# A change to a kernel

A Trainium2 kernel in Tile. Each change is traced through the code before it is run; then its result is given, and at the end why.

## The inputs

From the reference program:

~~~python
D_MODEL = 1024
BATCH = 1
SEQ = 128
DEPTH = 2
DEC_BATCH = 1
DEC_SEQ = 256
PAST_LEN = 128
GRID_W = 64
ROPE_THETA = 10000.0
EPS = 1e-6
Q_BLOCK = 128
N_MOD = 9
D_FF = 2816
DA_HEADS = 6
DA_QK = 32
DA_V = 2 * DA_QK
DA_WIDTH = DA_HEADS * DA_V
MLA_HEADS = 6
MLA_Q_RANK = 256
MLA_KV_RANK = 128
MLA_NOPE = 64
MLA_ROPE = 32
MLA_V = 64
MLA_WIDTH = MLA_HEADS * MLA_V
S5_WIDTH = D_MODEL - DA_WIDTH - MLA_WIDTH
S5_CH = 16
S5_GROUPS = S5_WIDTH // S5_CH
S5_STATE = 64
MIX_WIDTH = DA_WIDTH + MLA_WIDTH + S5_WIDTH
IN_SIZES = (DA_HEADS * 2 * DA_QK, DA_HEADS * 2 * DA_QK, DA_WIDTH, MLA_Q_RANK, MLA_KV_RANK, MLA_ROPE, S5_WIDTH)
IN_COLS = 3 * DA_WIDTH + MLA_Q_RANK + MLA_KV_RANK + MLA_ROPE + S5_WIDTH
kernel_name = 'hybrid_dit_diffattn_mla_s5_step'
F32 = jnp.float32
~~~

The reference program's inputs, by name, type and shape:

~~~text
x_prompt: float32 [1, 128, 1024]
x_sample: float32 [1, 256, 1024]
cache_diff_k: float32 [1, 2, 128, 6, 64]
cache_diff_v: float32 [1, 2, 128, 6, 64]
cache_mla_ckv: float32 [1, 2, 128, 128]
cache_mla_kpe: float32 [1, 2, 128, 32]
state_s5_re: float32 [1, 2, 2, 16, 64]
state_s5_im: float32 [1, 2, 2, 16, 64]
c: float32 [1, 1024]
c_ctx: float32 [1024]
w_ada: float32 [2, 1024, 9216]
b_ada: float32 [2, 9216]
norm_w: float32 [2, 3, 1024]
ffn_w_in: float32 [2, 2, 1024, 5632]
ffn_w_out: float32 [2, 2, 2816, 1024]
w_in: float32 [2, 1024, 1824]
diff_lambda: float32 [2, 4, 32]
diff_subln_w: float32 [2, 64]
mla_q_norm_w: float32 [2, 256]
mla_w_q_up: float32 [2, 256, 576]
mla_kv_norm_w: float32 [2, 128]
mla_w_kv_up: float32 [2, 128, 768]
s5_a_re: float32 [2, 2, 16, 64]
s5_a_im: float32 [2, 2, 16, 64]
s5_log_step: float32 [2, 2, 16]
s5_b_re: float32 [2, 2, 16, 64, 16]
s5_b_im: float32 [2, 2, 16, 64, 16]
s5_c_re: float32 [2, 2, 16, 16, 64]
s5_c_im: float32 [2, 2, 16, 16, 64]
s5_d: float32 [2, 16, 16]
s5_w_glu: float32 [2, 256, 256]
s5_b_glu: float32 [2, 256]
w_out: float32 [2, 1024, 1024]
final_norm_w: float32 [1024]
~~~

## The kernel

This version passes the check below. Parts that the changes do not touch are left out, as marked.

~~~python
import math
from contextlib import ExitStack
import numpy as np
import concourse.bass as bass
import concourse.tile as tile
from concourse import mybir
from concourse._compat import with_exitstack
F32 = mybir.dt.float32
FR = mybir.dt.float32r
I32 = mybir.dt.int32
AF = mybir.ActivationFunctionType
ALU = mybir.AluOpType
AX = mybir.AxisListType
D = 1024
NS = 256
NP = 128
NT = NS + NP
DEPTH = 2
NB = D // 128
DFF = 2816
NJ = DFF // 128
QUARTERS = ((0, 6), (6, 6), (12, 5), (17, 5))
HEADS = 6
EPS = 1e-6
GW = 64
NCH = NT // 8
RAWB, SPB = 3, 2
# ... lines 28 to 36 stand in the diff
    out, o = {}, 0
    for name, n in spec:
        out[name] = (o, o + n)
# ... lines 40 to 45 stand in the diff
    d = {}
    x = np.concatenate([a['x_sample'][0], a['x_prompt'][0]], 0)
    d['xT'] = x.reshape(NT, NB, 128).transpose(2, 1, 0).reshape(128, NB * NT)
    w = a['w_ada']
# ... lines 50 to 55 stand in the diff
        s = m.shape[:-1]
        return np.moveaxis(m.reshape(s + (8, 2, 16)), -2, -3).reshape(s + (256,))
    w = a['w_in']
    u = perm_cols(w[..., 1568:1824])
    q, k, v = (w[..., 384 * i:384 * i + 384].reshape(2, D, 3, 128) for i in range(3))
    cols = [u] + [m for b in range(3) for m in (q[:, :, b], k[:, :, b])]
    cols += [v[:, :, 0], v[:, :, 1], v[:, :, 2], w[..., 1408:1536], w[..., 1152:1408], w[..., 1472:1568]]
    w = np.concatenate(cols, -1).reshape(2, 8, 128, 1888)
    wa = w[..., :1792].reshape(2, 8, 128, WIN_PAIRS, 256).transpose(0, 2, 3, 1, 4).reshape(2, 128, 14336)
    wb = w[..., 1792:].transpose(0, 2, 1, 3).reshape(2, 128, 768)
    d['win'] = np.concatenate([wa, wb], -1)
    w = a['w_out']
    wc = np.moveaxis(perm_cols(np.moveaxis(w[:, 768:], 1, -1)), -1, 1)
    w = np.concatenate([w[:, :768], wc], 1)
    d['wout'] = w.reshape(2, 8, 128, 4, 256).transpose(0, 3, 2, 1, 4).reshape(2, 4, 128, 2048)
    qu = a['mla_w_q_up'].reshape(2, 2, 128, 576).transpose(0, 2, 1, 3).reshape(2, 128, 1152)
    kv = a['mla_w_kv_up'].reshape(2, 128, HEADS, 2, 64).transpose(0, 1, 3, 2, 4).reshape(2, 128, 768)
    gl = perm_cols(a['s5_w_glu'])
    gl = perm_cols(gl.transpose(0, 2, 1)).transpose(0, 2, 1)
    gl = gl.reshape(2, 2, 128, 256).transpose(0, 2, 1, 3).reshape(2, 128, 512)
    d['wsm'] = np.concatenate([qu, kv, gl], -1)
    def bmat(m):
        return m.reshape(2, 2, 8, 2, 64, 16).transpose(0, 3, 4, 1, 2, 5).reshape(2, 128, 256)
    def cmat(m):
        return m.reshape(2, 2, 8, 2, 16, 64).transpose(0, 3, 5, 1, 2, 4).reshape(2, 128, 256)
# ... lines 81 to 86 stand in the diff
    small = {
        'a_re': gstate(a['s5_a_re']), 'a_im': gstate(a['s5_a_im']), 'lstep': gstate(np.ascontiguousarray(ls)),
        'h0': h0,
        'b_ada': a['b_ada'].reshape(144, 128).T, 'nw': a['norm_w'].reshape(48, 128).T,
        'fnw': a['final_norm_w'].reshape(8, 128).T, 'qnw': a['mla_q_norm_w'].reshape(4, 128).T,
# ... lines 92 to 97 stand in the diff
    d['lam'] = np.broadcast_to(a['diff_lambda'].reshape(1, 256), (128, 256))
    d['kc'] = a['cache_diff_k'][0].reshape(2, 128, 3, 128).transpose(0, 3, 2, 1).reshape(2, 128, 384)
    d['vc'] = a['cache_diff_v'][0].reshape(2, 128, 384)
    d['ckvc'] = a['cache_mla_ckv'][0].transpose(0, 2, 1)
    d['kpec'] = a['cache_mla_kpe'][0].transpose(0, 2, 1)
    t = np.arange(NS)
    inv = np.float32(10000.0) ** (-np.arange(8, dtype=np.float32) / np.float32(8))
    cs, sn = [], []
    for pos in (t // GW, t % GW):
        ang = pos.astype(np.float32)[:, None] * inv[None, :]
        c, s = np.cos(ang), np.sin(ang)
        cs += [c, c]
# ... lines 110 to 116 stand in the diff
        'ident': np.eye(128, dtype=np.float32), 'cos': cs.reshape(128, 64),
        'sin': sn.reshape(128, 64),
        'mask16': (p[:, None] % 16 == np.arange(16)[None]).astype(np.float32),
        'hsum': (p[:, None] // 64 == np.arange(32)[None]).astype(np.float32) / np.float32(64),
        'hsel': (p[None] // 64 == p[:, None] % 32).astype(np.float32),
        'perm': (p[:, None] == (p[None] ^ 8)).astype(np.float32),
        'cosF': np.concatenate([pc] * 4, 0), 'sinF': np.concatenate([ps] * 4, 0),
    }
    d['const'] = np.concatenate([const[n] for n, _ in _CONST], 1)
    return {k: np.ascontiguousarray(v, dtype=np.float32) for k, v in d.items()}
_OUTS = {'yT': (128, NB * NT), 'ndk': (2, 128, 384), 'ndv': (2, 128, 384), 'nckv': (2, 128, 128),
         'nkpe': (2, 32, 128), 'ns5': (2, 128, 32)}
def _unlayout(o):
    y = o['yT'].reshape(128, NB, NT).transpose(2, 1, 0).reshape(NT, D)
    s5 = o['ns5'].reshape(2, 2, 64, 2, 2, 8).transpose(3, 0, 4, 5, 1, 2).reshape(2, 1, 2, 2, 16, 64)
    c = np.ascontiguousarray
    return (c(y[NS:][None]), c(y[:NS][None]), c(o['ndk'].reshape(2, 128, 3, 128).transpose(0, 3, 2, 1).reshape(1, 2, 128, 6, 64)),
            c(o['ndv'].reshape(1, 2, 128, 6, 64)), c(o['nckv'].transpose(0, 2, 1)[None]),
            c(o['nkpe'].transpose(0, 2, 1)[None]), c(s5[0]), c(s5[1]))
@with_exitstack
def trunk(ctx, tc, I, O):
    nc = tc.nc
    V, S, G, T = nc.vector, nc.scalar, nc.gpsimd, nc.tensor
    cst = ctx.enter_context(tc.tile_pool(name="cst", bufs=1))
    wp = ctx.enter_context(tc.tile_pool(name="wp", bufs=3))
    sp = ctx.enter_context(tc.tile_pool(name="sp", bufs=1))
    dr = ctx.enter_context(tc.tile_pool(name="dr", bufs=2, space=bass.MemoryType.DRAM))
    psp = ctx.enter_context(tc.tile_pool(name="psp", bufs=7, space=bass.MemoryType.PSUM))
# ... lines 145 to 153 stand in the diff
    cosT = co[:, CO['cos'][0]:CO['cos'][1]].rearrange("p (t e) -> p t e", t=2)
    sinT = co[:, CO['sin'][0]:CO['sin'][1]].rearrange("p (t e) -> p t e", t=2)
    perm = co[:, CO['perm'][0]:CO['perm'][1]]
    cosF = co[:, CO['cosF'][0]:CO['cosF'][1]]
    sinF = co[:, CO['sinF'][0]:CO['sinF'][1]]
# ... lines 159 to 165 stand in the diff
    V.memset(lsum[:, 1], 1.0 / 256)
    epst = cst.tile([128, 1], F32, name="epst")
    V.memset(epst, EPS)
    def tt(out, a, b, op, eng=None):
        return (eng or V).tensor_tensor(out, a, b, op=op)
    def mul(out, a, b, eng=None):
        return tt(out, a, b, ALU.mult, eng)
    def add(out, a, b, eng=None):
        return tt(out, a, b, ALU.add, eng)
    def sub(out, a, b, eng=None):
        return tt(out, a, b, ALU.subtract, eng)
    def ts(out, a, s1, s2=None, op0=ALU.mult, op1=ALU.add):
        if s2 is None:
            V.tensor_scalar(out, a, s1, None, op0=op0)
        else:
            V.tensor_scalar(out, a, s1, s2, op0=op0, op1=op1)
    def stt(out, a, s, b, op0, op1):
        V.scalar_tensor_tensor(out, a, s, b, op0=op0, op1=op1)
    def act(out, a, f, **k):
        S.activation(out, a, f, **k)
    def mm3(out, whi, wlo, xhi, xlo, first, last):
        T.matmul(out, whi, xhi, start=first, stop=False)
        T.matmul(out, whi, xlo, start=False, stop=False)
        T.matmul(out, wlo, xhi, start=False, stop=last)
    def load(src, n=2048):
        raw = wp.tile([128, 2048], F32, tag="raw", name="raw", bufs=RAWB)
        nc.sync.dma_start(raw[:, :n], src)
        return raw
    def split(view, k, n):
        hi = wp.tile([128, 1024], FR, tag="whi", name="whi", bufs=SPB)
        lo = wp.tile([128, 1024], FR, tag="wlo", name="wlo", bufs=SPB)
        h = hi[:, :k * n].rearrange("p (k n) -> p k n", k=k)
        l = lo[:, :k * n].rearrange("p (k n) -> p k n", k=k)
# ... lines 199 to 204 stand in the diff
    first_steps = set()
    def fill(n=1):
        for _ in range(n):
            if fillers:
                fillers.pop(0)()
    conds = cst.tile([128, 8, 32], F32, name="conds")
    V.memset(conds, 0.0)
    act(conds[:, :, 0:2], SMV('cond').rearrange("p (k c) -> p k c", c=2), AF.Silu)
    adaT = [cst.tile([128, 72, 2], F32, name=f"adaT{l}") for l in range(DEPTH)]
    bada = SMV('b_ada').rearrange("p (l b) -> p l b", l=2)
    def ada_steps(l, g):
        w = 512 if g < 4 else 256
        units = 8 if g < 4 else 4
        st = {}
        def unit(u):
            raw = load(I['wada'][l, g * 8 + u])
            if u == 0:
                st['ps'] = psp.tile([128, 512], F32, tag="ada", name="adaps", bufs=1)
            ps = st['ps']
            for kk in range(8 // units):
                k = u * (8 // units) + kk
                for q in range(4):
                    c0 = kk * 1024 + q * w
                    T.matmul(ps[32 * q:32 * q + 32, 0:w], conds[:, k, :], raw[:, c0:c0 + w],
                             start=(k == 0), stop=(k == 7))
            if u == units - 1:
                ad = sp.tile([128, 512], F32, tag="ad", name="ad")
                act(ad[:, :w], ps[:, :w], AF.Copy)
                pt = bank("adapt")
                nch = w // 128
                for c in range(nch):
                    T.transpose(pt[:, c * 128:(c + 1) * 128], ad[:, c * 128:(c + 1) * 128], ident)
                b0 = g * 16
                pv = pt[:, 0:nch * 128].rearrange("p (c q x) -> p q c x", c=nch, q=4)[:, :, :, 0:2]
                ov = adaT[l][:, b0:b0 + 4 * nch, :].rearrange("p (q c) x -> p q c x", c=nch)
                bv = bada[:, l, b0:b0 + 4 * nch].rearrange("p (q c) -> p q c", c=nch)
                for q in range(4):
                    add(ov[:, q], pv[:, q], bv[:, q, :, None].broadcast_to([128, nch, 2]))
        return [lambda u=u: unit(u) for u in range(units)]
    def mods(l, i):
        s = cst.tile([128, 8, 2], F32, name=f"mod{l}{i}")
        nw = SMV('nw').rearrange("p (l i k) -> p l i k", l=2, i=3)[:, l, i, :]
        stt(s, adaT[l][:, (3 * i + 1) * 8:(3 * i + 1) * 8 + 8, :], 1.0, nw[:, :, None].broadcast_to([128, 8, 2]),
            ALU.add, ALU.mult)
        return s, adaT[l][:, 3 * i * 8:3 * i * 8 + 8, :]
    def gates(l, i):
        g = adaT[l][:, (3 * i + 2) * 8:(3 * i + 2) * 8 + 8, :]
        if i == 1:
            return g
        h = cst.tile([128, 8, 2], F32, name=f"gate{l}{i}")
        ts(h, g, 0.5)
        return h
    xT = cst.tile([128, NB, NT], F32, name="xTt")
    CR = ((0, 0, NS), (1, NS, NT))
    def new_h():
        return [[sp.tile([128, NT + 2], FR, tag=f"h{x}{k}", name=f"h{x}{k}") for k in range(NB)] for x in "hl"]
    class Norm:
        def __init__(self):
            self.acc = sp.tile([128, NT], F32, tag="acc", name="acc")
        def block(self, k):
            if k == 0:
                act(self.acc, xT[:, 0, :], AF.Square)
            else:
# ... lines 268 to 277 stand in the diff
        act(a, v, AF.Sqrt, bias=epst[:p])
        r = sp.tile([128, n], F32, tag="sq", name="rs_r", bufs=2)[:p]
        V.reciprocal(r, a)
        stt(a, v, EPS, r, ALU.add, ALU.mult)
        stt(a, a, -0.5, r, ALU.mult, ALU.mult)
        out = sp.tile([128, n], F32, tag=tag, name="rs_out", bufs=2)[:p]
        stt(out, a, 1.5, r, ALU.add, ALU.mult)
        return out
    def ffn_h_block(h, s, sh, k):
        hh, hl = h[0][k], h[1][k]
        for c, a, b in CR:
            act(hh[:, a:b], xT[:, k, a:b], AF.Copy, scale=s[:, k, c:c + 1])
            stt(hl[:, a:b], xT[:, k, a:b], s[:, k, c:c + 1], hh[:, a:b], ALU.mult, ALU.subtract)
        G.tensor_copy(hh[:, NT:NT + 2], sh[:, k, :])
        sub(hl[:, NT:NT + 2], sh[:, k, :], hh[:, NT:NT + 2], G)
    def x_update(ps, m2, g):
        for h in range(2):
            m = 2 * m2 + h
            for c, a, b in CR:
                stt(xT[:, m, a:b], ps[h][:, a:b], g[:, m, c:c + 1], xT[:, m, a:b], ALU.mult, ALU.add)
# ... lines 298 to 304 stand in the diff
            hq = {}
            def new_quarter(q):
                hq[q] = (fp.tile([128, 6, NT], FR, tag="hidh", name="hidh", bufs=2),
                         fp.tile([128, 6, NT], FR, tag="hidl", name="hidl", bufs=2))
            st = {}
            def up_post(j, ps):
                q = [n for n, (a, c) in enumerate(QUARTERS) if a <= j < a + c][0]
                if q not in hq:
                    new_quarter(q)
                dh, dl = hq[q]
                jj = j - QUARTERS[q][0]
                if 'R' not in st:
                    st['R'] = norm.rstd()
                R = st['R']
                bb = fp.tile([128, 2, 2], F32, tag="bb", name="bb", bufs=2)
                t = fp.tile([128, 2, NT], F32, tag="t", name="t")
                for z in (1, 0):
                    V.tensor_copy(bb[:, z], ps[z][:, NT:NT + 2])
                    mul(t[:, z], ps[z][:, 0:NT], R)
                sl = fp.tile([128, NT], F32, tag="sl", name="sl", bufs=2)
                for c, a, b in CR:
                    act(sl[:, a:b], t[:, 1, a:b], AF.Silu, bias=bb[:, 1, c:c + 1])
                    stt(sl[:, a:b], t[:, 0, a:b], bb[:, 0, c:c + 1], sl[:, a:b], ALU.add, ALU.mult)
                act(dh[:, jj, :], sl, AF.Copy)
                st['last'] = sub(dl[:, jj, :], sl, dh[:, jj, :])
            def up_weights(j):
                raw = load(I['wfi'][l, i, j]).rearrange("p (k z n) -> p k z n", k=8, z=2)
                return [split(raw[:, :, z, :], 8, 128) for z in range(2)]
            def up(j):
                w = up_weights(j)
                ps = [bank("up"), bank("up")]
# ... lines 336 to 339 left out
                up_post(j, ps)
            def up_first():
                ws = [up_weights(j) for j in range(1)]
                pss = [[bank("up"), bank("up")] for _ in range(1)]
                for k in range(NB):
                    for w, ps in zip(ws, pss):
                        for z in range(2):
                            mm3(ps[z][:, :NT + 2], w[z][0][:, k, :], w[z][1][:, k, :], hh[k], hl[k],
                                k == 0, k == NB - 1)
                for j in range(1):
                    up_post(j, pss[j])
            def down(q, m2):
                j0, n = QUARTERS[q]
                raw = load(I['wfo'][l, i, m2, :, j0 * 256:(j0 + n) * 256], n * 256)
                raw = raw[:, :n * 256].rearrange("p (k z n) -> p k z n", k=n, z=2)
                ps = [bank("down"), bank("down")]
                dh, dl = hq[q]
                for z in range(2):
                    w = split(raw[:, :, z, :], n, 128)
                    for k in range(n):
                        mm3(ps[z][:, :NT], w[0][:, k, :], w[1][:, k, :], dh[:, k, :], dl[:, k, :],
                            k == 0, k == n - 1)
                g = gate()
                x_update(ps, m2, g)
                if q == 3:
                    after(2 * m2)
                    after(2 * m2 + 1)
                fill_after()
            def fill_after():
                if fillers and fillers[0] in first_steps:
                    with tc.issue_after(st['last'].ins):
# ... lines 371 to 378 stand in the diff
            for q in range(4):
                for m2 in range(4):
                    down(q, m2)
                if q + 2 < 4:
                    j0, n = QUARTERS[q + 2]
                    for j in range(j0, j0 + n):
                        up(j)
                        fill_after()
            while any(f in prepset for f in fillers):
                fill_after()
# ... lines 389 to 396 stand in the diff
        ts(xc, x, -87.0, 88.0, ALU.max, ALU.min)
        ts(kf, xc, 1.0 / math.log(2.0), MAGIC, ALU.mult, ALU.add)
        ts(kf, kf, MAGIC, None, ALU.subtract)
        ts(pw, kf, 127.0, 8388608.0, ALU.add, ALU.mult)
        stt(r, kf, -LN2H, xc, ALU.mult, ALU.add)
        stt(r, kf, -LN2L, r, ALU.mult, ALU.add)
        ts(p, r, 1.0 / 5040)
        for f in (720, 120, 24, 6, 2, 1):
            stt(p, p, 1.0 / f, r, ALU.add, ALU.mult)
        stt(out, p, 1.0, pw.bitcast(F32), ALU.add, ALU.mult)
    def vsin(out, th, n, shift):
        kf, r = tmp(n), tmp(n)
        ts(kf, th, 1.0 / (2 * math.pi), 0.25 if shift else 0.0)
        ts(kf, kf, MAGIC, None, ALU.add)
        ts(kf, kf, MAGIC, None, ALU.subtract)
        stt(r, kf, -PI2[0], th, ALU.mult, ALU.add)
        stt(r, kf, -PI2[1], r, ALU.mult, ALU.add)
        stt(r, kf, -PI2[2], r, ALU.mult, ALU.add)
        if shift:
            ts(r, r, math.pi / 2, None, ALU.add)
        ts(r, r, 3.1415925, -3.1415925, ALU.min, ALU.max)
        act(out, r, AF.Sin)
    def cmul(ore, oim, ar, ai, br, bi, m, n=None):
# ... lines 420 to 423 left out
        sub(ore, m[0], m[1])
        add(oim, m[2], m[3])
    lamv = cst.tile([128, 2], F32, name="lamv")
    lbr = cst.tile([128, 32], F32, name="lbr")
    lbi = cst.tile([128, 32], F32, name="lbi")
    cor = cst.tile([128, 32], F32, name="cor")
    coi = cst.tile([128, 32], F32, name="coi")
# ... lines 431 to 441 stand in the diff
        V.tensor_copy(ein[:, 0:32], SMV('lstep'))
        eo = tmp(36)
        vexp(eo, ein, 36)
        le = eo[:, 32:36].rearrange("p (l x) -> p l x", l=2)
        sub(lamv, le[:, :, 0], le[:, :, 1])
        for l in range(2):
            ts(lamv[:, l:l + 1], lamv[:, l:l + 1], 0.8 - 0.6 * math.exp(-0.3 * l), None, ALU.add)
        x, th, e, c, s_ = tmp(32), tmp(32), tmp(32), tmp(32), tmp(32)
        mul(x, SMV('a_re'), eo[:, 0:32])
        mul(th, SMV('a_im'), eo[:, 0:32])
# ... lines 452 to 456 left out
        m = [tmp(32) for _ in range(4)]
# ... lines 458 to 461 left out
        for _ in range(2):
            m = [tmp(32) for _ in range(4)]
            a, b = tmp(32), tmp(32)
# ... lines 465 to 467 left out
        d, n1, d2 = tmp(32), tmp(32), tmp(32)
        mul(d, SMV('a_re'), SMV('a_re'))
        mul(d2, SMV('a_im'), SMV('a_im'))
        add(d, d, d2)
# ... lines 472 to 483 left out
    def s5_prep(l, s5p):
        P = {'pool': s5p}
        c0 = 16 * l
        work = {}
        def powers():
            raw = cur['fp'].tile([128, 512], F32, tag="s5raw", name="s5b")
# ... lines 490 to 502 left out
            h0 = SMV('h0')[:, 32 * l:32 * l + 32].rearrange("p (r g) -> p r g", r=2)
# ... lines 504 to 512 left out
        def bbar():
            raw = work['raw']
# ... lines 515 to 526 left out
        def otab(d, hf):
# ... lines 528 to 534 left out
            sh = [128, 2, 9, 16]
# ... lines 536 to 544 left out
        def gtab(d, hf):
# ... lines 546 to 548 left out
            sh = [128, 2, 8, 16]
# ... lines 550 to 564 left out
        def kext():
            o, bd = P['O'], work['bd']
            pk = bank("kext")
# ... lines 568 to 590 left out
        def etab():
# ... lines 592 to 599 left out
            while n < 16:
# ... lines 601 to 606 left out
                sh = [128, 16, n]
# ... lines 608 to 627 left out
    def mixer(l, h, norm, P, s5stack, after, gate):
        oh, ol = [None], [None]
        with ExitStack() as ctx2:
            mp = ctx2.enter_context(tc.tile_pool(name="mix", bufs=1, reuse_waits="tile"))
# ... lines 632 to 638 left out
            def weights(u):
                n = 256 if u < WIN_PAIRS else 96
                raw = load(I['win'][l, :, 2048 * u:2048 * u + 8 * n], 8 * n)[:, :8 * n]
                raw = raw.rearrange("p (k n) -> p k n", k=8)
# ... lines 643 to 645 left out
            def product(u, outer=False):
                m = 128 if u < WIN_PAIRS else 96
                ws = weights(u)
                pss = [bank("pj") for _ in ws]
# ... lines 650 to 659 left out
                bb = mp.tile([128, 2], F32, tag="bb", name="bb", bufs=3)
# ... lines 661 to 666 left out
            def biased(dst, t, bb, c, p=slice(0, 128)):
                _, a, b = CR[c]
                act(dst, t[p, a:b], AF.Identity, bias=bb[p, c:c + 1])
            def rope_f(dst, src, p=slice(0, 128)):
                ps = bank("rot")
# ... lines 672 to 728 left out
            def s5_scan(d, px):
# ... lines 730 to 741 left out
                h2 = mp.tile([128, 2, 384], F32, tag="t768", name="hst", bufs=4)
                for r in range(2):
                    xv = m[2 * r].rearrange("p (g n) -> p g n", g=8)[:, :, n0]
# ... lines 745 to 762 left out
            def s5_demod(d):
                E = P['E']
                h2 = hst[d]
# ... lines 766 to 781 left out
                    V.tensor_copy(fr[:, :, :, nh], P['h0'][p, :, d * 8:d * 8 + 8])
                    if nz is not None:
                        V.memset(fr[:, :, :, nz], 0.0)
            def norm_blocks(tiles, sums, w, dsts):
                ps = bank("nps")
                for i, grp in enumerate(tiles):
                    for j, t in enumerate(grp):
                        sq = t384("nsq")
# ... lines 790 to 793 left out
                for i, grp in enumerate(tiles):
                    pr = bank("npr")
# ... lines 796 to 846 left out
            ckT = mp.tile([128, 512], F32, tag="ckT", name="ckT")
# ... lines 848 to 887 left out
            kpT = mp.tile([96, 512], F32, tag="kpT", name="kpT")
# ... lines 889 to 896 left out
            ap = ctx2.enter_context(tc.tile_pool(name="att", bufs=1, side="right", reuse_waits="tile"))
            wsm = ap.tile([128, 768], F32, tag="wsm", name="wsm")
            nc.scalar.dma_start(wsm, I['wsm'][l, :, 1152:1920])
            wk, wv = wsm[:, 0:384], wsm[:, 384:768]
# ... lines 901 to 945 left out
            def da_keys(b):
                kbd = ap.tile([128, 4, 512], F32, tag="kbd", name="kbd", bufs=2)
                kbds[b] = kbd
                G.memset(kbd, 0.0)
                for i in range(4):
                    p = slice(32 * i, 32 * i + 32)
                    ts(kbd[p, i, :], kT[p, b, :], DA_SCALE)
# ... lines 953 to 957 left out
            class DA:
                def __init__(self, b, h2, t, wt):
                    self.b, self.h2, self.t, self.wt = b, h2, t, wt
                    self.n, self.k0 = (384, 0) if t < 2 else (128, 384)
                def scores(self):
                    t, n = self.t, self.n
                    scs = []
                    for c in range(2):
                        sc = bank("sc")[:, :n]
                        T.matmul(sc, qT[:, self.b, t * 128:(t + 1) * 128],
                                 kbds[self.b][:, 2 * self.h2 + c, self.k0:self.k0 + n], start=True, stop=True)
                        scs.append(sc)
                    (e0, e1), r = softmax(scs, n)
                    mul(r[:, 1:2], r[:, 1:2], lamv[:, l:l + 1])
                    ts(e1, e1, r[:, 1:2])
                    stt(e0, e0, r[:, 0:1], e1, ALU.mult, ALU.subtract)
                    self.w = e0
                def finish(self):
                    wT, wTp = self.wt[self.h2]
                    t = self.t
                    wtrans(wT[:, :, t * 128:(t + 1) * 128] if t < 2 else wTp, self.w, self.n // 128)
                    if t == 2 and self.h2 == 1:
# ... lines 980 to 992 stand in the diff
                    self.n, self.k0 = (384, 0) if t < 2 else (128, 384)
                def scores(self):
                    t, n = self.t, self.n
                    sc = bank("sc")[:, :n]
                    T.matmul(sc, qT2[:, self.h, t * 128:(t + 1) * 128], kTs[self.h][:, self.k0:self.k0 + n],
                             start=True, stop=True)
                    (e,), r = softmax([sc], n)
                    ts(e, e, r[:, 0:1])
# ... lines 1001 to 1013 left out
            def mla_q(t):
                if not wqb:
                    wqb.append(load(I['wsm'][l, :, 0:1152], 1152)[:, :1152].rearrange("p (k n) -> p k n", k=2))
                wq = wqb[0]
                for z in range(2):
                    pq = bank("pq")
                    for k in range(2):
                        T.matmul(pq[:, 0:288], cT[:, k, t * 128:(t + 1) * 128], wq[:, k, 288 * z:288 * z + 288],
# ... lines 1022 to 1026 left out
            def mla_v(t):
                pt = bank("vt2p")
                T.matmul(pt[:, :384], ckT[:, t * 128:(t + 1) * 128], wv, start=True, stop=True)
                S.copy(vt2[:, t], pt[:, :384])
            def mla_qT(h_):
                pt = bank("qt2p")
                for t in range(3):
                    T.transpose(pt[:96, t * 128:(t + 1) * 128], qt2[:, t, h_ * 96:h_ * 96 + 96], ident)
                act(qT2[:, h_], pt[:96, :NT], AF.Copy, scale=MLA_SCALE)
            seqs = []
            for kind in ('da', 'mla'):
                sq_ = []
                for b in range(3):
                    wt = []
                    for h2 in range(2):
                        for t in range(3):
                            sq_.append((kind, b, h2, t, wt))
                seqs.append(sq_)
            units = []
            da, mla = seqs
            units = da[:6]
            for i in range(12):
                units += [mla[i], da[6 + i]]
            units += mla[12:]
            pre = {}
            early = ([lambda t=t: mla_q(t) for t in range(3)] + [lambda t=t: mla_v(t) for t in range(4)] +
                     [lambda h_=h_: mla_qT(h_) for h_ in range(6)])
# ... lines 1054 to 1063 stand in the diff
            for i in range(-LEAD, len(units) + LOOK):
                for f in pre.get(i + LEAD, []):
                    f()
                if 0 <= i < len(units):
                    kind, b, h2, t, wt = units[i]
                    if t == 0:
                        wt.append(wtiles())
                    objs[i] = DA(b, h2, t, wt) if kind == 'da' else MLA(2 * b + h2, t, wt)
# ... lines 1072 to 1076 left out
            for m2 in range(4):
                raw = load(I['wout'][l, m2]).rearrange("p (k z n) -> p k z n", k=8, z=2)
                ps = [bank("pout"), bank("pout")]
                for z in range(2):
                    w = split(raw[:, :, z, :], 8, 128)
                    for k in (6, 7, 0, 1, 2, 3, 4, 5):
                        mm3(ps[z][:, :NT], w[0][:, k, :], w[1][:, k, :], oh[0][k][:, :NT], ol[0][k][:, :NT],
                            k == 6, k == 5)
                x_update(ps, m2, gate())
                after(2 * m2)
                after(2 * m2 + 1)
                fill()
    def lazily(f):
        box = []
        def get():
            if not box:
# ... lines 1093 to 1102 stand in the diff
        p, steps = s5_prep(l, pool)
        prepset.update(steps)
# ... lines 1105 to 1125 stand in the diff
            if a:
                out.append(a.pop(0))
            if b:
                out.append(b.pop(0))
        return out
    fillers += ada_steps(0, 1) + inter(ada_steps(0, 2), prep)
    def drain(n):
        while len(fillers) > n:
            fill()
    for l in range(DEPTH):
        nx = {}
        def after_last(k):
            if k == 0:
                nx['n'] = Norm()
            nx['n'].block(k)
            act(xT[:, k], xT[:, k], AF.Copy, scale=SMV('fnw')[:, k:k + 1])
        def after_h(l2, i2):
            def f(k):
                if k == 0:
                    nx['n'] = Norm()
                    nx['s'], nx['sh'] = mods(l2, i2)
                    nx['h'] = new_h()
                nx['n'].block(k)
                ffn_h_block(nx['h'], nx['s'], nx['sh'], k)
            return f
# ... lines 1151 to 1157 stand in the diff
                fillers += ada_steps(1, 0) + ada_steps(1, 1) + ada_steps(1, 2)
        else:
            fillers += ada_steps(1, 3) + ada_steps(1, 4)
        mixer(l, nx['h'], nx['n'], P, s5stack, after_h(l, 2), lazily(lambda: gates(l, 1)))
        if not last:
            s5stack, P, prep = open_s5(l + 1)
            fillers += prep
        open_ffn()
        ffn(l, 1, nx['h'], nx['n'], lazily(lambda: gates(l, 2)), after_last if last else after_h(l + 1, 0), 4)
# ... lines 1167 to 1178 stand in the diff
    import concourse.bacc as bacc
    from concourse.bass_utils import run_bass_kernel_spmd
    arrays = _layout(inputs)
    nc = bacc.Bacc("TRN2", target_bir_lowering=False, num_devices=1)
    ins = {n: nc.dram_tensor(f"in_{n}", arrays[n].shape, F32, kind="ExternalInput").ap() for n in _NAMES}
    outs = {n: nc.dram_tensor(f"out_{n}", s, F32, kind="ExternalOutput").ap() for n, s in _OUTS.items()}
    with tile.TileContext(nc, schedule_with_timeline_sim=True) as tc:
        trunk(tc, ins, outs)
    r = run_bass_kernel_spmd(nc, [{f"in_{n}": arrays[n] for n in _NAMES}], core_ids=[0])
    return _unlayout({n: np.asarray(r.results[0][f"out_{n}"]) for n in _OUTS})
~~~

## The check

Each version is built for the chip and then run in the instruction-level simulator with its race detector on. The run must end, and the outputs must be finite and agree with the reference within bounds. A version can fail by a data race, a semaphore race, a deadlock, NaN or inf, wrong values, a read of memory that it has not written, or a refusal by the build. The simulator fills memory that was never written with NaN and refuses most reads of bytes that still belong to an earlier tile. Tile gives a tile its slot at its first write; tiles of one tag take their slots in the order in which the code first writes them, while other ready work may be reordered; a deadlock over slots is found when the kernel is built.

## Change 1, to the kernel above

~~~diff
--- before.py
+++ after.py
@@ -28,9 +28,9 @@
 WIN_PAIRS = 7
 DA_SCALE = 32 ** -0.5
 MLA_SCALE = 96 ** -0.5
-_SMALL = (('a_re', 32), ('a_im', 32), ('lstep', 32), ('h0', 64),
-          ('b_ada', 144), ('nw', 48), ('fnw', 8), ('qnw', 4), ('kvnw', 2), ('subln', 2),
-          ('bglu', 4), ('d', 4), ('cond', 16))
+_SMALL = (('cond', 16), ('sel', 4), ('b_ada', 144), ('nw', 48),
+          ('a_re', 32), ('a_im', 32), ('lstep', 32), ('h0', 64),
+          ('fnw', 8), ('qnw', 4), ('kvnw', 2), ('subln', 2), ('bglu', 4), ('d', 4))
 _CONST = (('ident', 128), ('cos', 64), ('sin', 64), ('mask16', 16), ('hsum', 32), ('hsel', 128),
           ('perm', 128), ('cosF', 256), ('sinF', 256))
 def _offsets(spec):
@@ -40,6 +40,7 @@
         o += n
     return out, o
 SM, NSMALL = _offsets(_SMALL)
+NEARLY = SM['a_re'][0]
 CO, NCONST = _offsets(_CONST)
 def _layout(inp):
     a = {k: np.asarray(v) for k, v in inp.items()}
@@ -50,6 +51,7 @@
     wa = w[:, :, :8192].reshape(2, 8, 128, 4, 2048).transpose(0, 3, 1, 2, 4).reshape(2, 32, 128, 2048)
     wb = w[:, :, 8192:].reshape(2, 4, 2, 128, 1024).transpose(0, 1, 3, 2, 4).reshape(2, 4, 128, 2048)
     d['wada'] = np.concatenate([wa, wb], 1)
+    d['wada'][0, :8] = w[0, :, :2048].reshape(8, 128, 2, 8, 128).transpose(3, 1, 0, 2, 4).reshape(8, 128, 2048)
     d['wfi'] = a['ffn_w_in'].reshape(2, 2, 8, 128, 2, NJ, 128).transpose(0, 1, 5, 3, 2, 4, 6).reshape(2, 2, NJ, 128, 2048)
     d['wfo'] = a['ffn_w_out'].reshape(2, 2, NJ, 128, 4, 256).transpose(0, 1, 4, 3, 2, 5).reshape(2, 2, 4, 128, NJ * 256)
     def perm_cols(m):
@@ -81,6 +83,7 @@
     d['s5'] = np.concatenate([bmat(a['s5_b_re']), bmat(a['s5_b_im']), cmat(a['s5_c_re']), cmat(a['s5_c_im'])], -1)
     def gstate(m):
         return m.reshape(2, 2, 8, 2, 64).transpose(3, 4, 0, 1, 2).reshape(128, 32)
+    p = np.arange(128)
     ls = np.broadcast_to(a['s5_log_step'][..., None], (2, 2, 16, 64))
     h0 = np.stack([gstate(a['state_s5_re'][0]), gstate(a['state_s5_im'][0])], 1)
     h0 = h0.reshape(128, 2, 2, 16).transpose(0, 2, 1, 3).reshape(128, 64)
@@ -92,6 +95,7 @@
         'kvnw': a['mla_kv_norm_w'].T, 'subln': np.concatenate([a['diff_subln_w'].T] * 2, 0),
         'bglu': perm_cols(a['s5_b_glu']).reshape(4, 128).T,
         'd': a['s5_d'].reshape(2, 2, 128).transpose(2, 0, 1).reshape(128, 4),
+        'sel': np.stack([p // 64 * 2 + p % 32 == n for n in range(4)], 1).astype(np.float32),
         'cond': np.stack([a['c'][0], a['c_ctx']], 1).reshape(8, 128, 2).transpose(1, 0, 2).reshape(128, 16),
     }
     d['small'] = np.concatenate([small[n] for n, _ in _SMALL], 1)
@@ -110,7 +114,6 @@
         sn += [-s, s]
     cs = np.concatenate(cs, 1).astype(np.float32).reshape(2, 128, 32).transpose(1, 0, 2)
     sn = np.concatenate(sn, 1).astype(np.float32).reshape(2, 128, 32).transpose(1, 0, 2)
-    p = np.arange(128)
     pc = cs.transpose(1, 0, 2).reshape(NS, 32).T
     ps = sn.transpose(1, 0, 2).reshape(NS, 32).T
     const = {
@@ -145,9 +148,8 @@
     def bank(name):
         return psp.tile([128, 512], F32, tag="P", name=name)
     sm = cst.tile([128, NSMALL], F32, name="sm")
-    nc.scalar.dma_start(sm, I['small'])
+    nc.scalar.dma_start(sm[:, :NEARLY], I['small'][:, :NEARLY])
     co = cst.tile([128, NCONST], F32, name="co")
-    nc.scalar.dma_start(co, I['const'])
     def SMV(n):
         return sm[:, SM[n][0]:SM[n][1]]
     ident = co[:, CO['ident'][0]:CO['ident'][1]]
@@ -159,7 +161,7 @@
     mask16 = co[:, CO['mask16'][0]:CO['mask16'][1]]
     hsum = co[:, CO['hsum'][0]:CO['hsum'][1]]
     hsel = co[:, CO['hsel'][0]:CO['hsel'][1]]
-    ones = cst.tile([128, 128], F32, name="ones")
+    ones = cst.tile([128, 1], F32, name="ones")
     V.memset(ones, 1.0 / D)
     lsum = cst.tile([128, 2, 32], F32, name="lsum")
     V.memset(lsum[:, 0], 1.0 / 128)
@@ -199,6 +201,8 @@
         act(h, view, AF.Copy)
         sub(l, view, h)
         return h, l
+    def tmp(n, dt=F32):
+        return sp.tile([128, n], dt, tag="tiny", name="tiny", bufs=12)
     fillers = []
     cur = {}
     prepset = set()
@@ -268,10 +272,33 @@
                 sq = sp.tile([128, NT], F32, tag="sq", name="sq", bufs=2)
                 act(sq, xT[:, k, :], AF.Square)
                 add(self.acc, self.acc, sq)
-        def rstd(self):
+        def rstd(self, keep=True):
             pm = bank("pm")
-            T.matmul(pm[:, :NT], ones, self.acc, start=True, stop=True)
-            return rsqrt(pm[:, :NT], "R")
+            for t in range(3):
+                T.matmul(pm[:, t:t + 1], self.acc[:, 128 * t:128 * t + 128], ones, start=True, stop=True)
+            r = rsqrt_small(pm[:, 0:3], 3)
+            pr = bank("pr")
+            for t in range(3):
+                T.matmul(pr[:, 128 * t:128 * t + 128], r[:, t:t + 1].broadcast_to([128, 128]), ident,
+                         start=True, stop=True)
+            if not keep:
+                return pr[:, :NT]
+            R = sp.tile([128, NT], F32, tag="R", name="R", bufs=2)
+            act(R, pr[:, :NT], AF.Copy)
+            return R
+    def rsqrt_small(v, n):
+        x, i, y, a = tmp(n), tmp(n, I32), tmp(n, I32), tmp(n)
+        ts(x, v, EPS, None, ALU.add)
+        ts(i, x.bitcast(I32), 1, None, ALU.logical_shift_right)
+        ts(y, i, -1, 0x5f3759df)
+        y = y.bitcast(F32)
+        for _ in range(3):
+            mul(a, x, y)
+            stt(a, a, -0.5, y, ALU.mult, ALU.mult)
+            z = tmp(n)
+            stt(z, a, 1.5, y, ALU.add, ALU.mult)
+            y = z
+        return y
     def rsqrt(v, tag, p=128):
         n = v.shape[-1]
         a = sp.tile([128, n], F32, tag="sq", name="rs_a", bufs=2)[:p]
@@ -298,7 +325,7 @@
     def open_ffn():
         cur['stack'] = ExitStack()
         cur['fp'] = cur['stack'].enter_context(tc.tile_pool(name="ffn", bufs=1, reuse_waits="tile"))
-    def ffn(l, i, h, norm, gate, after, quiet=0):
+    def ffn(l, i, h, norm, gate, after, quiet=0, started=()):
         hh, hl = h
         fp = cur['fp']
         with cur['stack']:
@@ -371,8 +398,11 @@
                         fill()
                 else:
                     fill()
-            up_first()
-            for j in range(1, 12):
+            for j, ps in enumerate(started):
+                up_post(j, ps)
+            if not started:
+                up_first()
+            for j in range(max(1, len(started)), 12):
                 up(j)
                 if j >= quiet:
                     fill_after()
@@ -389,8 +419,6 @@
     MAGIC = 12582912.0
     LN2H, LN2L = 0.693145751953125, 1.42860677e-06
     PI2 = (6.28125, 0.0019350051879882812, 2 * math.pi - 6.28125 - 0.0019350051879882812)
-    def tmp(n, dt=F32):
-        return sp.tile([128, n], dt, tag="tiny", name="tiny", bufs=12)
     def vexp(out, x, n):
         xc, kf, r, p = tmp(n), tmp(n), tmp(n), tmp(n)
         pw = tmp(n, I32)
@@ -431,11 +459,11 @@
     zc = cst.tile([128, 32], F32, name="zc")
     zs = cst.tile([128, 32], F32, name="zs")
     r8 = cst.tile([128, 32], F32, name="r8")
-    def s5_common():
-        lt = sp.tile([128, 256], F32, tag="acc", name="lt")
+    def s5_common(pool):
+        lt = pool.tile([128, 256], F32, tag="lt", name="lt")
         nc.scalar.dma_start(lt, I['lam'])
         lv = lt.rearrange("p (l x n) -> p l x n", l=2, x=4)
-        pr = sp.tile([128, 2, 2, 32], F32, tag="sq", name="lamp", bufs=2)
+        pr = pool.tile([128, 2, 2, 32], F32, tag="lamp", name="lamp")
         mul(pr, lv[:, :, 0::2, :], lv[:, :, 1::2, :])
         ein = tmp(36)
         V.tensor_reduce(ein[:, 32:36].rearrange("p (l x) -> p l x", l=2), pr, axis=AX.X, op=ALU.add)
@@ -980,13 +1008,14 @@
                         po = pv(vtm, self.b, [w[0] for w in self.wt], [w[1] for w in self.wt])
                         V.tensor_copy(oT[:, self.b], po[:, :NT])
             kTs = {}
-            def mla_keys(h_):
+            def mla_keys(b):
                 pk = bank("pk")
-                T.matmul(pk[:64], wk[:, 64 * h_:64 * h_ + 64], ckT, start=True, stop=True)
-                k_ = ap.tile([96, 512], F32, tag="kTh", name="kTh", bufs=3)
-                S.copy(k_[0:64], pk[:64])
-                G.tensor_copy(k_[64:96], kpT[64:96])
-                kTs[h_] = k_
+                T.matmul(pk, wk[:, 128 * b:128 * b + 128], ckT, start=True, stop=True)
+                for h2 in range(2):
+                    k_ = ap.tile([96, 512], F32, tag="kTh", name="kTh", bufs=3)
+                    (S.copy if h2 else V.tensor_copy)(k_[0:64], pk[64 * h2:64 * h2 + 64])
+                    G.tensor_copy(k_[64:96], kpT[64:96])
+                    kTs[2 * b + h2] = k_
             class MLA:
                 def __init__(self, h_, t, wt):
                     self.h, self.t, self.wt = h_, t, wt
@@ -1054,10 +1083,8 @@
             for i, f in enumerate(early):
                 pre.setdefault(i, []).append(f)
             for i, (kind, b, h2, t, wt) in enumerate(units):
-                if t == 0 and kind == 'mla':
-                    pre.setdefault(i, []).append(lambda h_=2 * b + h2: mla_keys(h_))
-                if t == 0 and h2 == 0 and kind == 'da':
-                    pre.setdefault(i, []).append(lambda b=b: da_keys(b))
+                if t == 0 and h2 == 0:
+                    pre.setdefault(i, []).append(lambda b=b, f=da_keys if kind == 'da' else mla_keys: f(b))
             LEAD, LOOK = 2, 3
             pre.setdefault(30 + LOOK + LEAD, []).append(da_out)
             objs = {}
@@ -1093,10 +1120,6 @@
                 box.append(f())
             return box[0]
         return get
-    a0 = ada_steps(0, 0)
-    for f in a0[:2]:
-        f()
-    s5_common()
     def open_s5(l):
         st = ExitStack()
         pool = st.enter_context(tc.tile_pool(name="s5", bufs=1, side="right", reuse_waits="tile"))
@@ -1105,21 +1128,54 @@
         if l:
             first_steps.update(steps[:1])
         return st, p, steps
+    NF = 3
+    xv = I['xT'].rearrange("p (k n) -> p k n", k=NB)
+    def start(stp):
+        norm, h = Norm(), new_h()
+        s = cst.tile([128, 8, 2], F32, name="mod00")
+        nw = SMV('nw').rearrange("p (l i k) -> p l i k", l=2, i=3)[:, 0, 0, :]
+        av = adaT[0][:, 0:16, :].rearrange("p (z k) x -> p z k x", z=2)
+        bv = bada[:, 0, 0:16].rearrange("p (z k) -> p z k", z=2)
+        pss = [[bank("up"), bank("up")] for _ in range(NF)]
+        nx = 0
+        for k in range(NB):
+            while nx < min(NB, k + 1 + k // 2):
+                nc.sync.dma_start(xT[:, nx], xv[:, nx])
+                norm.block(nx)
+                nx += 1
+            raw = stp.tile([128, 2048], F32, tag="araw", name="araw", bufs=4)
+            nc.sync.dma_start(raw, I['wada'][0, k])
+            wr = stp.tile([128, NF, 256], F32, tag="wr", name="wr", bufs=4)
+            nc.sync.dma_start(wr, I['wfi'][0, 0, 0:NF, :, 256 * k:256 * k + 256].rearrange("j p n -> p j n"))
+            ps = psp.tile([128, 512], F32, tag="ada", name="adaps", bufs=1)
+            for kk in range(8):
+                for z in range(2):
+                    q = 32 * (2 * z + kk % 2)
+                    T.matmul(ps[q:q + 32, 0:128], conds[:, kk, :], raw[:, 256 * kk + 128 * z:256 * kk + 128 * z + 128],
+                             start=(kk < 2), stop=(kk > 5))
+            ad = stp.tile([128, 128], F32, tag="ad0", name="ad0", bufs=2)
+            act(ad, ps[:, 0:128], AF.Copy)
+            T.matmul(ps[:, 128:132], ad, SMV('sel'), start=True, stop=True)
+            add(av[:, :, k, :], ps[:, 128:132].rearrange("p (z x) -> p z x", z=2),
+                bv[:, :, k, None].broadcast_to([128, 2, 2]))
+            stt(s[:, k], av[:, 1, k], 1.0, nw[:, k:k + 1].broadcast_to([128, 2]), ALU.add, ALU.mult)
+            ffn_h_block(h, s, av[:, 0], k)
+            wh, wl = split(wr, NF, 256)
+            for j in range(NF):
+                for z in range(2):
+                    c = slice(128 * z, 128 * z + 128)
+                    mm3(pss[j][z][:, :NT + 2], wh[:, j, c], wl[:, j, c], h[0][k], h[1][k], k == 0, k == NB - 1)
+            if k == 0:
+                nc.scalar.dma_start(sm[:, NEARLY:], I['small'][:, NEARLY:])
+                nc.scalar.dma_start(co[:, 0:128], I['const'][:, 0:128])
+            if k == 1:
+                s5_common(stp)
+        return norm, h, pss
+    open_ffn()
+    with tc.tile_pool(name="start", bufs=1, side="right", reuse_waits="tile") as stp:
+        norm, h, pss = start(stp)
+    nc.scalar.dma_start(co[:, 128:], I['const'][:, 128:])
     s5stack, P, prep = open_s5(0)
-    open_ffn()
-    for f in a0[2:]:
-        f()
-    nc.sync.dma_start(xT, I['xT'].rearrange("p (k n) -> p k n", k=NB))
-    for f in prep[:8]:
-        f()
-    prep = prep[8:]
-    norm = Norm()
-    for k in range(NB):
-        norm.block(k)
-    s, sh = mods(0, 0)
-    h = new_h()
-    for k in range(NB):
-        ffn_h_block(h, s, sh, k)
     def inter(a, b):
         out = []
         while a or b:
@@ -1151,7 +1207,7 @@
         last = l + 1 == DEPTH
         if l:
             open_ffn()
-        ffn(l, 0, h, norm, lazily(lambda: gates(l, 0)), after_h(l, 1))
+        ffn(l, 0, h, norm, lazily(lambda: gates(l, 0)), after_h(l, 1), 0, () if l else pss)
         if l == 0:
             fillers += ada_steps(0, 3) + ada_steps(0, 4)
             if not last:
@@ -1167,12 +1223,11 @@
         norm = nx['n']
         if not last:
             h = nx['h']
-    R = norm.rstd()
+    R = norm.rstd(keep=False)
     yv = O['yT'].rearrange("p (k n) -> p k n", k=NB)
     for k in range(0, NB, 2):
-        eng = G if k == 4 else V
         for z in (k, k + 1):
-            mul(xT[:, z], xT[:, z], R, eng)
+            mul(xT[:, z], xT[:, z], R)
         (nc.sync if k % 4 else nc.scalar).dma_start(yv[:, k:k + 2], xT[:, k:k + 2])
 _NAMES = ('xT', 'wada', 'wfi', 'wfo', 'win', 'wout', 'wsm', 's5', 'small', 'lam', 'kc', 'vc', 'ckvc', 'kpec', 'const')
 def kernel(**inputs):
~~~

### Trace

1. The hunks in order.
- `_SMALL` is reordered and gains `sel`; `NEARLY` marks the first late column.
- `wada[0, :8]` gets a second layout. `p` moves up, and `sel` is built from it.
- `small` and `const` loads are cut in parts; `ones` becomes [128, 1]; `tmp` moves up.
- `rstd` uses banks `pm` and `pr`, and `rsqrt_small` uses tag `tiny` (12 slots).
- `ffn` takes `started`; `s5_common` takes a pool.
- `mla_keys` works per pair, with tag `kTh` (3 slots).
- `start` adds tags `araw`, `wr`, `ad0`, six `P` banks and the `ada` bank.
- All `prep` steps become fillers. The last norm reads R from PSUM, on V only.

2. Small inputs. `NEARLY` = 16+4+144+48 = 212. The first DMA brings `cond`, `sel`, `b_ada` and `nw`, which are all that `conds` and `start` at k=0 read. `a_re`, `a_im` and `lstep` are first read in `s5_common(stp)` at k=1, after `nc.scalar.dma_start(sm[:, NEARLY:], ...)` is traced at k=0. `h0` and `fnw` are later still. `ident` is const 0:128, also traced at k=0, and its first reader is `rstd`. The remaining constants load before any filler. The printed part of `s5_common` reads no constant; its left-out lines cannot be checked.

3. Is the new `wada` layout the one that `start` indexes? The rows of `w[0, :, :2048]` split as (kk, p) and the columns as (z, kb, n). `transpose(3, 1, 0, 2, 4)` gives (kb, p, kk, z, n), so the free offset is 256kk+128z+n, as `raw[:, 256 * kk + 128 * z:...]` reads. Chunk z*8+kb is shift for z=0 and scale for z=1, as `mods` had it. `ada_steps(0, 0)` is called no more, so the overwritten blocks have no old reader.

4. Ada products. q = 32*(2z + kk%2). kk=0 gives quadrants 0 and 2, and kk=1 gives 1 and 3, each with start=True. kk=6 and 7 stop them. Four groups are open in one bank. The Trainium skill's page on PSUM puts the zero region at bank times written quadrants, so no start clears another group's bits. The [128,32] stationary fills all 32 rows of each quadrant, so `act(ad, ps[:, 0:128])` reads only written bytes.

5. Does `sel` pick wrong rows? `p // 64 * 2 + p % 32 == n` is true for p=0, 32 at n=0, but also for p=2, 34 at n=2, which belong to z=0. Those rows come from condition columns 2 and 3, and `V.memset(conds, 0.0)` leaves these at zero. They add 0. Rows 64 and 96 give n=2, rows 65 and 97 n=3. The result [n, 2z+x] fits `"p (z x) -> p z x"`. This matmul needs `ad`, hence follows the ACT read; its start clears bits and not data, and nothing accumulates in the old groups any more. With one `ada` slot the next k waits for V's `add`.

6. xT. Limits k+1+k//2 are 1, 2, 4, 5, 7, 8, so block k is loaded before `ffn_h_block(..., k)` and `acc` takes all eight blocks. `s[:, k]` and `av[:, 0]` are [128,2] and [128,8,2], right for their readers. GpSimd reads `adaT`, which is SBUF.

7. Up products. `wfi` free order is (k, z, n), so columns 256k:256k+256 hold both z. `wr` is [128,3,256]; `split(wr, 3, 256)` fills 768 of 1024. Each of six banks gets start at k=0, stop at k=7 and 386 columns, within 512. Other banks do not disturb them.

8. PSUM slots at `up_post(0, pss[0])`: six `up` tiles are live and `pm` takes the seventh. Does `pr` deadlock? Its first write needs `r`. `pm` is read only by `ts(x, v, EPS, ...)`, before `r` exists. Its release therefore precedes `pr` and depends on nothing later. `pr` ends at `act(R, pr...)`, then the pairs free one by one before `up(3)` writes its banks. The slots are just enough.

9. `rstd` arithmetic. acc[:,128t:128t+128] as stationary against 1/D gives the token mean in column t, tokens on partitions. Column t's start clears bits only, so earlier columns keep their data. The stationary r[:, t:t+1] broadcast against `ident` gives out[m,n] = r[n] on all partitions. The step of 0 is along the free dimension; partitions still come from dim 0.

10. `rsqrt_small`. The shift is a raw-bit operation, exact on the lane. `ts(y, i, -1, 0x5f3759df)` runs in fp32: i is near 5.3e8 and the result near 1.06e9, below 2^31, so rounding costs some tens of units of 2^23 per binade. Is that too coarse? The seed is off by about 3.4 percent anyway; three Newton steps give about 2e-3, 5e-6, then fp32 rounding. `a = -0.5*x*y*y`, `z = (a+1.5)*y` is the right step. The integer immediates should be taken as numbers; the skill does not say how a builder encodes them, so some doubt stays.

11. `tiny`: x, i, y, a and three z are seven tiles of 12. Could unfinished `prep` tiles hold the rest? `rstd` in `ffn` runs before that call's fillers, and prep steps are drained by `while any(f in prepset for f in fillers)` before `ffn` ends. No prep sequence straddles it.

12. Filler counts. Ups 3..11 give 9 fills before `down(0, 0)` calls `gates(0, 0)`, which needs chunks 16..23. Those take the 8 steps of `ada_steps(0, 1)`: enough by one. `mods(0, 1)` at `down(3, 0)` needs chunks to 39. The last `ada_steps(0, 2)` step is number 8+15 = 23. Fills by then are 9 + 12 downs + 10 ups = 31. Prep keeps its order.

13. `mla_keys`. mla[6] is unit 18, so `pre` fires at i=16. Head 0's last unit is mla[2], index 10; head 1 is still used by mla[5], index 16. Live then: heads 1, 2, 3, exactly three slots, and head 3 waits only for head 0 or another already traced release. b=2 fires at i=28 with head 3 live plus 4, 5. The lines that place `scores()` are left out; the count rests on scores at i. `wk[:, 128b:128b+128]` holds two heads in order. V reads partitions 0..63 and ACT 64..127 of `pk`, into separate tiles; both starts are quadrant starts.

14. Space. `start` holds 4*8192 + 4*3072 + 2*512 + 1024 + 512 = 47616 bytes a partition beside the FFN pool of about 57 KiB and about 100 KiB in the other visible pools. That is a little over 200 KiB of about 208. The s5 pool opens on the right after `start` closes, with `reuse_waits="tile"`. Tile orders the reuse.

15. Final norm. `mul(xT, xT, R)` has one PSUM input and is on V, so the rules that bar GpSimd from PSUM and a second PSUM input are kept. `pr` stays live till the last multiply and nothing else asks for banks.

16. Weighing. No step reached a failure. The riskiest access is `pr` with six `up` banks held; `ts(x, v, EPS, None, ALU.add)` as sole reader of `pm` closes it. The remaining doubts are the integer immediates and the unseen `scores()` placement. The forecast is a pass.

Verdict before the run: it passes the check (chance of passing: 82 in 100).

### Result

The version passed the check.

## Why change 1 passed

A near version deadlocked:

~~~text
DeadlockException: Deadlock detected!
Tile et_3511 (needed by I-3512, InstMemset from kernel.py::621) is waiting for a slot of tag 'bd' of pool 'ffn' (bufs=1); all of that tag's slots are held by bd_1754.
Tile lt_239 (needed by I-240, InstDMACopy from kernel.py::464) is waiting for a slot of tag 'acc' of pool 'sp' (bufs=1); all of that tag's slots are held by acc_99.
Tile s5c_1892 (needed by I-1893, InstDMACopy from kernel.py::559) is waiting for a slot of tag 's5raw' of pool 'ffn' (bufs=1); all of that tag's slots are held by s5b_1582.
[cut]
~~~

From that version to this one:

~~~diff
--- before.py
+++ after.py
@@ -460,9 +460,9 @@
     zs = cst.tile([128, 32], F32, name="zs")
     r8 = cst.tile([128, 32], F32, name="r8")
-    def s5_common():
-        lt = sp.tile([128, 256], F32, tag="acc", name="lt")
+    def s5_common(pool):
+        lt = pool.tile([128, 256], F32, tag="lt", name="lt")
         nc.scalar.dma_start(lt, I['lam'])
         lv = lt.rearrange("p (l x n) -> p l x n", l=2, x=4)
-        pr = sp.tile([128, 2, 2, 32], F32, tag="sq", name="lamp", bufs=2)
+        pr = pool.tile([128, 2, 2, 32], F32, tag="lamp", name="lamp")
         mul(pr, lv[:, :, 0::2, :], lv[:, :, 1::2, :])
         ein = tmp(36)
@@ -1170,5 +1170,5 @@
                 nc.scalar.dma_start(co[:, 0:128], I['const'][:, 0:128])
             if k == 1:
-                s5_common()
+                s5_common(stp)
         return norm, h, pss
     open_ffn()
~~~

The change puts `s5_common` inside `start` at `k == 1`, while the Norm's `acc` is live. By then `k + 1 + k // 2` has given 1 and 2, so only blocks 0 and 1 are accumulated. Blocks 2 to 7 and the `rstd` matmuls still need `acc`.

The near version took `lt` from `sp` tag `acc` (one slot) and `lamp` from tag `sq` (two slots). The message names one edge: `lt_239` waits for the slot held by `acc_99`. The rest of the cycle is likely, read from the code, since the message is cut:
- `lamp` is written by `mul(pr, lv...)` and needs `lt`.
- The later `sq` tiles of `norm.block` are first written after `lamp`, in the tag's code order.
- `add(self.acc, self.acc, sq)` needs those tiles, and `acc_99` is released only after it and `rstd`.

The waits on `bd` and `s5raw` are in later filler work and likely follow from this.

`pool.tile([128, 256], F32, tag="lt", name="lt")`, `tag="lamp"` and `s5_common(stp)` cut both links. In the older kernel `s5_common()` ran before `norm = Norm()`, so the shared tags were free. The deciding rule, one tag's first writes in code order, comes from the stated check.

The trace in hindsight. The forecast was right, but no step tested the riskiest place. Step 1 notes "`s5_common` takes a pool"; step 2 looks only at its inputs, and step 14 only counts its 1024 and 512 bytes. Tags `acc` and `sq` are never weighed against the live Norm.

Step 16 is false in "The riskiest access is `pr` with six `up` banks held": it is `lt` and `lamp` at `k == 1`, closed by their own tags in `stp`.

The recounted 212, 47616, seven `tiny` tiles, 9 fills, step 23 and 31 fills hold. Step 13 rests on the unseen placement of `scores()`, step 14 on estimated totals, step 10 on immediate encoding. The pass settles these for the build and simulator only; the chip was not run.

To carry over. When a helper that borrows a shared pool tag is moved into the life of another tile of that tag, check whether that tile's remaining accesses need anything queued behind the helper, including slots of a second shared tag.
